# A change to a kernel

A Trainium2 kernel in Tile. Each change is traced through the code before it is run; then its result is given, and at the end why.

## The inputs

From the reference program:

~~~python
D_MODEL = 1024
BATCH = 1
SEQ = 256
DEPTH = 1
GRID_W = 64
CTX_LEN = 256
ATT_HEADS = 8
ATT_KV_HEADS = 2
ATT_GROUP = ATT_HEADS // ATT_KV_HEADS
ATT_HEAD_DIM = 64
ATT_WIDTH = ATT_HEADS * ATT_HEAD_DIM
ATT_KV_WIDTH = ATT_KV_HEADS * ATT_HEAD_DIM
WINDOW = 128
BLOCK = 128
ROPE_BASE = 10000.0
HG_WIDTH = D_MODEL // 2
HG_EXPAND = 128
HG_HEADS = HG_WIDTH // HG_EXPAND
CHUNK = 64
D_FF = 2816
N_MOD = 9
IN_WIDTH = ATT_WIDTH + 2 * ATT_KV_WIDTH + 5 * HG_WIDTH + 2 * D_MODEL
EPS = 1e-6
NEG_INF = -1e30
DEPTH_2 = 2
N_AB_LAYERS = (DEPTH_2 + 1) // 2
N_C_LAYERS = DEPTH_2 // 2
RW_HEADS = 8
RW_HEAD_DIM = 64
RW_DIM = RW_HEADS * RW_HEAD_DIM
DECAY_LORA = 64
ICLR_LORA = 64
GATE_LORA = 128
RW_COLS = 3 * RW_DIM + 2 * DECAY_LORA + 2 * ICLR_LORA + GATE_LORA
RW_SPLITS = (RW_DIM, 2 * RW_DIM, 3 * RW_DIM, 3 * RW_DIM + DECAY_LORA, 3 * RW_DIM + 2 * DECAY_LORA,
             3 * RW_DIM + 2 * DECAY_LORA + ICLR_LORA, 3 * RW_DIM + 2 * DECAY_LORA + 2 * ICLR_LORA)
def setup_inputs(seed=0):
    out = dict(first_inputs(seed))
    for name, value in second_inputs(seed + 1).items():
        if name != "x":
            out[name + "_2"] = value
    return out
def setup_inputs(seed=0):
    import zlib
    import numpy as np
    out = dict(_drawn_inputs(seed))
    spreads = {}
    factors = {'norm_pre': 3.459,
     'norm_post': 3.553,
     'attn_sink': 8.0,
     'hgrn_lb_bwd': 2.862,
     'hgrn_norm': 7.136,
     'norm1_g_2': 2.855,
     'rw_w2_2': 3.354,
     'rw_ln_w_2': 3.634,
     'rw_ln_b_2': 3.663,
     'mla_g_qa_2': 6.811,
     'mla_g_kva_2': 3.649,
     'mla_g_q_2': 8.0,
     'mla_g_k_2': 8.0,
     'gqa_g_q_2': 6.496,
     'gqa_g_k_2': 8.0}
    for name, (base, spread) in spreads.items():
        noise = np.random.default_rng([zlib.crc32(name.encode()), seed]).standard_normal(out[name].shape)
        drawn = base * np.exp(spread * noise) if base else spread * noise
        out[name] = jnp.asarray(drawn.astype(out[name].dtype))
    for name, factor in factors.items():
        out[name] = (out[name] * factor).astype(out[name].dtype)
    return out
~~~

## The kernel

This version passes the check below. Parts that the changes do not touch are left out, as marked.

~~~python
import contextlib
import itertools
import math
import numpy as np
import concourse.bass as bass
import concourse.tile as tile
from concourse import mybir
F32 = mybir.dt.float32
BF16 = mybir.dt.bfloat16
F32R = mybir.dt.float32r
I32 = mybir.dt.int32
U32 = mybir.dt.uint32
AF = mybir.ActivationFunctionType
OP = mybir.AluOpType
AX = mybir.AxisListType
PSUM = bass.MemoryType.PSUM
D = 1024
T = 256
FF = 2816
EPS = 1e-6
RW = 1920
NE = 16
# ... lines 23 to 25 left out
def _consts():
    i = np.arange(128)
    s, t = i[:, None], i[None, :]
    same = (s // 64) == (t // 64)
# ... lines 30 to 66 left out
    rows = []
# ... lines 68 to 76 left out
    cs = np.concatenate(rows, 1).astype(np.float32)
# ... lines 78 to 84 left out
class _HT:
    def __init__(self, net, nk, ntok, name, t=None):
        self.per = 1024 // ntok
        self.tiles = [[(t or net.t)(min(self.per, nk - k), ntok, dt=F32R, name=f"{name}_{z}") for k in range(0, nk, self.per)]
                      for z in "hl"]
    def part(self, z, k, c0, n):
        return self.tiles[z][k // self.per][:, k % self.per, c0:c0 + n]
    def pair(self, k, c0, n):
        return self.part(0, k, c0, n), self.part(1, k, c0, n)
    def both(self, k, nk, c0, n):
        a = k % self.per
        return [self.tiles[z][k // self.per][:, a:a + nk, c0:c0 + n] for z in (0, 1)]
class _Net:
    def __init__(self, tc, io, dbg=None):
        self.tc, self.nc, self.io, self.dbg = tc, tc.nc, io, dbg or {}
        self.slots = None
        self.fill = self.wx = None
        self.wn = {"raw": 0, "hi": 0}
    def pool(self, name, bufs=1, **kw):
        return self.tc.tile_pool(name=name, bufs=bufs, **kw)
    @contextlib.contextmanager
    def phase(self, name, **counts):
        with self.pool(name, reuse_waits="tile") as p:
            before, self.slots = self.slots, (p, dict(dict(s=32, h=8, q=4, b=8, f=8), **counts))
            yield self.slots
            self.slots = before
# ... lines 111 to 118 left out
    def t(self, *shape, dt=F32, name="t"):
        p, counts = self.slots
        n = int(np.prod(shape))
        for size, key in ((32, "s"), (128, "h"), (256, "q"), (520, "b"), (1024, "f")):
            if n <= size:
                return p.tile([128, *shape], dt, name=name, tag="sl_" + key, bufs=counts[key])
        raise ValueError(shape)
    def ht(self, nk, ntok, name, t=None):
        return _HT(self, nk, ntok, name, t)
    def rows(self, name):
        return [self.t(1024, name=f"{name}{i}") for i in range(2)]
    def acc(self, name="acc"):
        return self.ps.tile([128, 512], F32, name=name, tag="acc", bufs=4)
    def sm(self, name="sm"):
        return self.ps.tile([128, 512], F32, name=name, tag="sm", bufs=4)
    def dram(self, shape, dt, name):
        return self.tc.dram_tile(shape, dt, name=name)
    def dma(self, out, in_):
        return self.nc.sync.dma_start(out=out, in_=in_)
    def mm(self, out, lhsT, rhs, start=True, stop=True):
        self.nc.tensor.matmul(out, lhsT=lhsT, rhs=rhs, start=start, stop=stop)
    def mm3(self, out, l, r, start, stop):
        mm = self.nc.tensor.matmul
        mm(out, lhsT=l[0], rhs=r[0], start=start, stop=False)
        mm(out, lhsT=l[0], rhs=r[1], start=False, stop=False)
        mm(out, lhsT=l[1], rhs=r[0], start=False, stop=stop)
    def tr(self, out, in_):
        self.nc.tensor.transpose(out, in_, self.ident[:in_.shape[0], :in_.shape[0]])
    def act(self, out, in_, f=AF.Copy, **kw):
        self.nc.scalar.activation(out, in_, f, **kw)
    def cp(self, out, in_):
        self.nc.vector.tensor_copy(out=out, in_=in_)
    def tt(self, out, a, b, op, e=None):
        (e or self.nc.vector).tensor_tensor(out=out, in0=a, in1=b, op=op)
    def ts(self, out, a, s1, s2, op0, op1=None, e=None):
        kw = dict(op1=op1) if op1 is not None else {}
        (e or self.nc.vector).tensor_scalar(out=out, in0=a, scalar1=s1, scalar2=s2, op0=op0, **kw)
    def stt(self, out, a, s, b, op0, op1, **kw):
        self.nc.vector.scalar_tensor_tensor(out=out, in0=a, scalar=s, in1=b, op0=op0, op1=op1, **kw)
    def red(self, out, in_, op=OP.add):
        self.nc.vector.tensor_reduce(out=out, in_=in_, axis=AX.X, op=op)
    def split(self, parts, src, e=None):
        self.act(parts[0], src)
        self.tt(parts[1], src, parts[0], OP.subtract, e)
    def rsqrt(self, ss, n, eps):
        m = ss.shape[1]
        t, r = self.t(m, name="rs_t"), self.t(m, name="rs_r")
        self.ts(t, ss, 1.0 / n, eps, OP.mult, OP.add)
        self.tt(r, t, self.mhalf[:, :m], OP.pow, e=self.nc.gpsimd)
        return r
    def row_rms(self, x, n, eps=EPS):
        ss = self.t(1, name="rms_ss")
        self.act(self.junk[:, :n], x, AF.Square, accum_out=ss)
        return self.rsqrt(ss, n, eps)
    def diag(self, r):
        dg = self.t(128, name="diag")
        self.ts(dg, self.ident, r, None, OP.mult)
        return dg
    def w_pool(self, n, extra):
        self.wn[n] += 1
        base = WBUFS[n]
        if self.wx is None or self.wn[n] % (base + extra) < base:
# ... lines 181 to 187 stand in the diff
        parts = [p.tile([128, *raw.shape[1:]], F32R, name=f"w_{z}", tag=f"w_{z}", bufs=n) for z in ("hi", "lo")]
        self.split(parts, raw, e)
        return parts
    def w(self, ap, a, b, e=None):
        raw = self.w_raw(a, b)
        self.dma(raw, ap.rearrange("(k p) f -> p k f", p=128))
        return self.w_split(raw, e)
    def w_by(self, w, e):
        return lambda k0, kn, c0, n: self.w(w[k0 * 128:(k0 + kn) * 128, c0:c0 + n], kn, n, e)
    def w_cat(self, wg, wu):
        def load(k0, kn, c0, n):
            raw = self.w_raw(kn, 512)
            for i, w in enumerate((wg, wu)):
                self.dma(raw[:, :, i * 256:(i + 1) * 256], w[k0 * 128:(k0 + kn) * 128, :].rearrange("(k p) f -> p k f", p=128))
            return self.w_split(raw)
# ... lines 203 to 206 left out
    def setup(self, es):
        nc, io = self.nc, self.io
        c = self.cpool = es.enter_context(self.pool("cpool"))
        self.ps = es.enter_context(self.pool("ps", space=PSUM))
        self.wp = es.enter_context(self.pool("wp"))
        names, _ = _consts()
        tri = c.tile([128, len(names), 128], F32, name="tri")
        self.dma(tri, io["k_tri"].rearrange("n p f -> p n f"))
        self.k = {n: tri[:, i, :] for i, n in enumerate(names)}
        self.ident = self.k["ident"]
        self.ident_r = c.tile([128, 128], F32R, name="ident_r")
        self.cp(self.ident_r, self.ident)
        self.ksm = c.tile([128, 32], F32, name="ksm")
        self.dma(self.ksm, io["k_small"])
# ... lines 221 to 223 left out
        self.cp(self.id64[0:64], self.ident[0:64, 0:64])
        self.cp(self.id64[64:128], self.ident[64:128, 64:128])
        self.junk = c.tile([128, 1024], BF16, name="junk")
        self.rw = [c.tile([128, 8, 16], F32R, name=f"rw{z}") for z in "hl"]
        self.tokr = c.tile([128, 4, 2], F32R, name="tokr")
        self.vT = c.tile([128, 128], F32, name="vT")
        with self.phase("setup", h=3):
# ... lines 231 to 246 left out
            sv = self.t(128, name="sv")
# ... lines 248 to 262 left out
    def ada(self, pool, which, w, bias, boff, ncols, tag, groups):
        rows = self.dram([2, ncols], F32, f"ada_{tag}")
        for g in range((ncols + 2047) // 2048):
            c0 = g * 2048
            nch = min(4, (ncols - c0) // 512)
            ps = self.sm()
            for k in range(8):
                raws = []
                for c2 in range(nch // 2):
                    raw = self.w_raw(2, 512)
# ... lines 273 to 295 left out
        for _ in range(n):
# ... lines 297 to 310 left out
    def gate(self, groups, j, v, post=None, scale=1.0):
        out = self.t(1024, name="gate")
        rows = groups[0][0]
        self.dma(out, _rep(rows, 128, v * rows.shape[1] + j * 1024, 1024))
        if post is not None:
            gp = self.t(1024, name="gate_post")
            self.dma(gp, _rep(post[0], 128, post[1], 1024))
            self.stt(out, out, scale, gp, OP.mult, OP.mult)
        return out
    def norm_T(self, groups, name="h"):
        tiles, cols = [], []
        for xs, gs, sh in groups:
            c0 = len(tiles) * 128
            for x in xs:
                tiles.append((x, self.diag(self.row_rms(x, D))))
            cols.append((c0, len(tiles) * 128, gs, sh))
        n = len(tiles) * 128
        ht = self.ht(8, n, name)
        for kk in range(8):
            ps = self.sm()
            for i, (x, dg) in enumerate(tiles):
                self.mm(ps[:, i * 128:(i + 1) * 128], x[:, kk * 128:(kk + 1) * 128], dg)
            h = self.t(n, name="nt_h")
            hi, lo = ht.pair(kk, 0, n)
            for c0, c1, gs, sh in cols:
                self.act(hi[:, c0:c1], ps[:, c0:c1], AF.Identity, scale=gs[:, kk:kk + 1], bias=sh[:, kk:kk + 1])
                self.ts(h[:, c0:c1], ps[:, c0:c1], gs[:, kk:kk + 1], sh[:, kk:kk + 1], OP.mult, OP.add)
            self.tt(lo, h, hi, OP.subtract, self.nc.gpsimd if kk % 2 else None)
        return ht
    def post(self, x, y, G, norm=True):
        if norm:
            self.stt(y, y, self.row_rms(y, D), G, OP.mult, OP.mult)
        else:
            self.tt(y, y, G, OP.mult)
        self.tt(x, x, y, OP.add)
    def transpose_split(self, rows, nk, name):
        ht = self.ht(nk, 256, name)
        for k2 in range(0, nk, 2):
            ps = self.sm()
            for a in range(2):
                for i in range(2):
                    self.tr(ps[:, (a * 2 + i) * 128:(a * 2 + i + 1) * 128], rows(i, k2 + a))
            self.split(ht.both(k2, 2, 0, 256), ps.rearrange("p (a t) -> p a t", a=2))
# ... lines 354 to 359 stand in the diff
            for k0 in range(0, kt, step):
# ... lines 361 to 372 stand in the diff
                    use(i, c0, n, ps[i, c0])
    def to_rows(self, y):
        def use(i, c, n, ps):
            self.cp(y[i][:, c:c + n], ps[:, :n])
        return use
    def ffn512(self, ht, w_in, w_out, y):
        gsz = 4
        for g0 in range(0, 22, gsz):
            fs = list(range(g0, min(22, g0 + gsz)))
            a_t = self.ht(len(fs), 512, "f_a")
            for f0 in fs[::2]:
                pg = {}
                for u in range(2):
                    for f in (f0, f0 + 1):
                        pg[f, u] = self.acc()
                    for kh in range(2):
# ... lines 389 to 391 left out
                        for f in (f0, f0 + 1):
                            o = (f - f0) * 128
                            for k in range(4):
                                kk = kh * 4 + k
                                self.mm3(pg[f, u], (wt[0][:, k, o:o + 128], wt[1][:, k, o:o + 128]),
                                         ht.pair(kk, 0, 512), kk == 0, kk == 7)
                for f in (f0, f0 + 1):
# ... lines 399 to 401 left out
                    self.split(a_t.pair(f - g0, 0, 512), a)
            for dh in range(2):
                po = [self.acc() for _ in range(4)]
                for i0 in range(0, len(fs), 2):
                    wt = self.w(w_out[fs[i0] * 128:fs[i0] * 128 + 256, dh * 512:(dh + 1) * 512], 2, 512)
                    self.tick()
                    for j in range(2):
                        i = i0 + j
                        for t in range(4):
                            self.mm3(po[t], a_t.pair(i, t * 128, 128), (wt[0][:, j, :], wt[1][:, j, :]), i == 0, i == len(fs) - 1)
# ... lines 412 to 452 left out
    def attend(self, npair, q_of, k_of, v_of, nk, scale, o_t, ok, sink=None, mask=None):
        nkt = nk // 128
        for pr in range(npair):
            po = self.sm("po")
            pts = [self.t(nkt, 256, name="at_pt") for _ in range(2)]
            for par, pt in enumerate(pts):
                h = 2 * pr + par
                for qt in range(2):
                    s = self.acc("at_s")
                    self.mm(s[:, :nk], q_of(h, qt), k_of(h))
                    if mask is not None:
                        c0, m = mask(qt)
# ... lines 465 to 489 left out
    def rope(self, out, x, cs, nh, hd, view=None):
        q = hd // 4
        a, b = self.t(nh, hd, name="ro_a"), self.t(nh, hd, name="ro_b")
        self.tt(a, x, cs[:, None, 0:hd].to_broadcast([128, nh, hd]), OP.mult)
        xv = x.rearrange("p h (g s q) -> p h g s q", g=2, s=2)
        bv = b.rearrange("p h (g s q) -> p h g s q", g=2, s=2)
        sv = cs[:, None, hd:2 * hd].rearrange("p o (g s q) -> p o g s q", g=2, s=2)
        for s in range(2):
            self.tt(bv[:, :, :, s, :], xv[:, :, :, 1 - s, :], sv[:, :, :, s, :].to_broadcast([128, nh, 2, q]), OP.mult)
        view = view or (lambda z: z)
        self.tt(out, view(a), view(b), OP.add)
    def head_norm(self, x, nh, hd, gain):
        t = self.t(nh, hd, name="hn_t")
        self.act(t, x, AF.Square)
        ss = self.t(nh, name="hn_ss")
        self.red(ss, t)
        r = self.rsqrt(ss, hd, EPS)
        self.tt(x, x, r[:, :, None].to_broadcast([128, nh, hd]), OP.mult)
        self.tt(x, x, gain[:, None, :].to_broadcast([128, nh, hd]), OP.mult)
    def lower_bounds(self):
        io = self.io
# ... lines 511 to 531 left out
    def mixer1(self, ht):
        nc, io = self.nc, self.io
# ... lines 534 to 541 left out
        sq, hg, q, gs = [], [], [], []
        def use(i, c, n, ps):
# ... lines 544 to 574 left out
        for d in range(2):
            cols = slice(d * 512, d * 512 + 512)
# ... lines 577 to 591 left out
        qT = self.t(4, 256, name="hqT")
        kT = [self.t(4, 256, name="hkT") for _ in range(2)]
# ... lines 594 to 617 left out
        for d in range(2):
# ... lines 619 to 627 left out
            for li, h in enumerate((128, 64, 32, 16, 8, 4, 2, 1, 0)):
                if h:
                    x = self.t(4, 256, name="hx")
                    nb = 1024 // (2 * h)
# ... lines 632 to 674 left out
        cs = self.t(2, 192, name="cs")
# ... lines 676 to 678 left out
        qr = [self.t(8, 64, name="qr") for _ in range(2)]
        kr = [self.t(2, 64, name="kr") for _ in range(2)]
# ... lines 681 to 687 left out
        ps = self.sm()
# ... lines 689 to 694 left out
        for _ in self.attend(4, lambda h, qt: aqT[64 * (h // 4):64 * (h // 4) + 64, h % 4, qt * 128:(qt + 1) * 128],
                    lambda h: akT[64 * (h // 4):64 * (h // 4) + 64, :],
                    lambda h, kt: kv[kt][:, 128 + 64 * (h // 4):192 + 64 * (h // 4)],
                    512, 0.125, o_t, 0, sink=sink, mask=mask):
# ... lines 699 to 730 left out
        ps = self.sm()
# ... lines 732 to 736 left out
        for src, n, s1, s2 in (("rw_mu_2", 15, -1.0, 1.0), ("rw_mu_2", 15, 0.5, 0.0), ("rw_k_a_2", 4, -1.0, 1.0),
                               ("mla_g_q_2", 2, 1.0, 0.0)):
# ... lines 739 to 750 left out
    def proj_T(self, ht, w, kt, blocks, use):
        for j in range(0, len(blocks), 2):
            pair = blocks[j:j + 2]
# ... lines 754 to 760 left out
        ps = self.sm()
# ... lines 762 to 766 left out
    def head_spread(self, r):
        rb = self.t(8, 64, name="hs_r")
        self.cp(rb, r[:, :, None].to_broadcast([128, 8, 64]))
        ps = self.sm()
# ... lines 771 to 776 left out
    def mixer_ab(self, ht, keep, is_x):
        nc, io = self.nc, self.io
# ... lines 779 to 781 left out
        def mixed(blocks, dst):
            def use(pair, ps):
# ... lines 784 to 825 left out
        for _ in la:
            self.tick(1)
        w_out = io["ab_w_out_2"][0]
        part = [self.t(1024, name="ab_part") for _ in range(2)]
        def use_y(i, c, n, ps):
            self.tt(part[i][:, c:c + n], ps[:, :n], part[i][:, c:c + n], OP.add)
        both = [[(0, 512), (512, 512)]]
# ... lines 833 to 836 left out
    def rwkv(self, hf, mixed, LO, sg, a2, g2, keep, is_x, orw):
# ... lines 838 to 852 left out
        kk = self.t(2, 256, name="ab_kk")
# ... lines 854 to 858 left out
        ps = self.head_spread(rr)
# ... lines 860 to 895 left out
        self.tt(ks, ks, R, OP.mult, e=pool)
        def v8(z):
            return z.rearrange("p (x t) -> p x t", x=8)
        def mk(d, l, kept):
# ... lines 900 to 1007 left out
        ps = self.sm()
# ... lines 1009 to 1013 left out
        ps = self.sm()
# ... lines 1015 to 1019 left out
        sq = self.t(2, 256, name="ab_sq")
# ... lines 1021 to 1032 left out
    def mla(self, ht, keep, is_x, om):
        nc, io = self.nc, self.io
# ... lines 1035 to 1039 left out
        kr = []
        def use(pair, ps):
            for a, (c0, n) in enumerate(pair):
# ... lines 1043 to 1052 left out
                sq, f = self.t(256, name="la_sq"), self.t(256, name="la_f")
# ... lines 1054 to 1078 left out
        def use_kv(i, c, n, ps):
            pv_ = ps.rearrange("p (h d) -> p h d", h=4)
            h0 = c // 128
# ... lines 1082 to 1084 left out
        self.proj(lat[1], (0, 128), io["mla_w_kv_up_2"][0], 256, [[(0, 512), (512, 512)]], use_kv)
        yield
        if is_x:
            cs = self.t(2, 192, name="cs")
            self.dma(cs, io["k_cs"].rearrange("(a p) f -> p a f", p=128))
            tb = []
            for n in ("mla_g_q_2", "mla_g_k_2"):
                g, t = self.row(n, 64, 32), self.t(2, 64, name="csg")
                for i in range(2):
                    self.tt(t[:, i, 0:32], cs[:, i, 128:160], g, OP.mult)
                    tv, sv, gv = [z.rearrange("p (g s q) -> p g s q", g=2, s=2) for z in (t[:, i, 32:64], cs[:, i, 160:192], g)]
                    for s in range(2):
                        self.tt(tv[:, :, s, :], sv[:, :, s, :], gv[:, :, 1 - s, :], OP.mult)
                tb.append(t)
        qT = [self.t(4, 256, name="mla_qT") for _ in range(2)]
        kTn = [self.t(4, 256, name="mla_kT") if is_x else self.zp.tile([128, 4, 256], F32, name=f"mla_kT{z}") for z in range(2)]
        for i in range(2):
            self.cp(ks[i][:, :, 64:96], kr[0][:, i, None, :].to_broadcast([128, 8, 32]))
            for z, (x_, dst) in enumerate(((qs[i], qT), (ks[i], kTn))):
                t = self.t(8, 96, name="hn_t")
                self.act(t, x_, AF.Square)
                ss = self.t(8, name="hn_ss")
                self.red(ss, t)
                r = self.rsqrt(ss, 96, EPS)
                self.tt(x_, x_, r[:, :, None].to_broadcast([128, 8, 96]), OP.mult, e=pool if z else None)
                if is_x:
                    self.rope(x_[:, :, 64:96], x_[:, :, 64:96], tb[z][:, i, :], 8, 32)
                g = col(("mla_g_q_2", 1.0) if is_x else "mla_g_q_2", z)
                for h2 in range(2):
                    ps = self.sm()
                    for h in range(4):
                        self.tr(ps[0:96, h * 128:(h + 1) * 128], x_[:, 4 * h2 + h, :])
                    self.act(dst[h2][0:96, :, i * 128:(i + 1) * 128], ps[0:96].rearrange("p (h t) -> p h t", h=4), scale=g[0:96])
            yield
        keep.setdefault("v", []).extend(vv)
        keep.setdefault("kT", []).append(kTn)
        nk = 256 * len(keep["kT"])
        keys = {}
        def k_of(h):
            if nk == 256:
                return kTn[h // 4][0:96, h % 4, :]
            if h not in keys:
                t = keys[h] = self.t(512, name="mla_kk")
                for z in range(2):
                    nc.gpsimd.tensor_copy(out=t[0:96, z * 256:(z + 1) * 256], in_=keep["kT"][z][h // 4][0:96, h % 4, :])
# ... lines 1130 to 1136 stand in the diff
        cs = self.t(2, 192, name="cs")
        self.dma(cs, io["k_cs"].rearrange("(a p) f -> p a f", p=128))
        q = [[self.t(8, 64, name="gq_q") for _ in range(2)] for _ in range(2)]
        k = [self.t(4, 64, name="gq_k") for _ in range(4)]
        v = [self.t(4, 64, name="gq_v") for _ in range(4)]
        def use(i, c, n, ps):
            pv = ps.rearrange("p (h d) -> p h d", h=8)
            if c < 1024:
                self.cp(q[i][c // 512], pv)
# ... lines 1146 to 1180 stand in the diff
            return slice(b, b + 64)
        for _ in self.attend(8, lambda h, qt: qT[h // 8][rows(h), h % 4, qt * 128:(qt + 1) * 128],
                    lambda h: kT[h // 8][rows(h), :], lambda h, kt: v[kt][:, h // 4, :], 512, 0.125, o_t, 0):
            pass
        y = self.rows("y")
        self.proj(o_t, (0, 128), io["gqa_w_out_2"][0], D, [[(0, 512), (512, 512)]], self.to_rows(y))
        return y
    def route(self, ht, n):
        nc, io = self.nc, self.io
        rb = self.row("router_b_2", 0, 16)
        p0 = self.sm()
        for k in range(8):
            self.mm3(p0[0:16, :n * 128], [r[:, k, :] for r in self.rw], ht.pair(k, 0, n * 128), k == 0, k == 7)
        lT = self.t(n * 128, name="ro_lT")
        self.cp(lT[0:16], p0[0:16, :n * 128])
        ps = self.sm()
        for i in range(n):
            self.tr(ps[:, i * 16:(i + 1) * 16], lT[0:16, i * 128:(i + 1) * 128])
# ... lines 1199 to 1201 left out
        self.tt(b, sc, rb[:, None, :].to_broadcast([128, n, 16]), OP.add)
# ... lines 1203 to 1207 left out
        self.red(gs.rearrange("p t g -> p (t g)"), pr, OP.max)
        def first(oh, vals, m, order):
            kv = key[:, :, :m]
            self.red(mx, vals, OP.max)
            self.tt(kv, vals, mx[:, :, None].to_broadcast([128, n, m]), OP.is_equal)
            self.tt(kv, kv, order[:, None, :].to_broadcast([128, n, m]), OP.mult)
            self.red(mx, kv, OP.max)
            self.tt(oh, kv, mx[:, :, None].to_broadcast([128, n, m]), OP.is_equal)
        first(sg, gs, 4, self.ksm[:, 16:20])
        self.ts(sg, sg, 1.0, 1e30, OP.subtract, OP.mult)
        self.tt(bq, bq, sg.rearrange("p t g -> p (t g)")[:, :, None].to_broadcast([128, n * 4, 4]), OP.add)
        ohs, ws = [], []
        for j in range(2):
            oh, w = self.t(n, 16, name="ro_oh"), self.t(n, name="ro_wt")
            first(oh, b, 16, self.ksm[:, 0:16])
            if j == 0:
                self.stt(b, oh, -1e31, b, OP.mult, OP.add)
            self.tt(key, oh, sc, OP.mult)
            self.red(w, key)
            ohs.append(oh)
            ws.append(w)
        den = self.t(n, name="ro_den")
        self.tt(den, ws[0], ws[1], OP.add)
        nc.vector.reciprocal(out=den, in_=den)
# ... lines 1232 to 1238 stand in the diff
            got[i] = ps
        self.proj(ht, toks, self.w_cat(wg, wu), D, [[(0, 512)]], use1)
        m = len(toks)
        a_t = self.ht(2, m * 128, "ga_a", t)
        rows = []
        for i in range(m):
            s, a = t(256, name="ga_s"), t(256, name="ga_m")
            self.act(s, got[i][:, :256], AF.Silu)
            self.tt(a, s, got[i][:, 256:], OP.mult)
            rows.append(a)
        yield
        for i in range(m):
            ps = self.sm()
# ... lines 1252 to 1257 stand in the diff
        nc, io = self.nc, self.io
        n = len(xs)
        ntok = n * 128
        nb = cap // 128
        tag = f"{l}{cap}"
# ... lines 1263 to 1270 stand in the diff
            for z in range(2):
                r = slice(z * 512, (z + 1) * 512)
                if pick:
                    for j in range(2):
                        ps = self.sm()
                        for k in range(4):
                            self.mm(ps[:, k * 128:(k + 1) * 128], ht.part(j, 4 * z + k, i * 128, 128), self.ident_r)
                        (self.cp if j else self.act)(row[j][:, r], ps)
                    continue
                ps = self.sm()
                for k in range(4):
                    for j, part in enumerate(ht.pair(4 * z + k, i * 128, 128)):
                        self.mm(ps[:, k * 128:(k + 1) * 128], part, self.ident_r, j == 0, j == 1)
                self.act(row[:, r], ps)
# ... lines 1285 to 1358 stand in the diff
                                             in_offset=bass.IndirectOffsetOnAxis(ap=idx[e * nb + b], axis=0))
                kn = min(4, et.per)
                for k0 in range(0, 8, kn):
                    ps = self.sm()
                    for k in range(kn):
                        self.tr(ps[:, k * 128:(k + 1) * 128], hg[:, (k0 + k) * 128:(k0 + k + 1) * 128])
                    self.split(et.both(k0, kn, b * 128, 128), ps[:, :kn * 128].rearrange("p (k t) -> p k t", k=kn))
            yield
# ... lines 1367 to 1392 stand in the diff
                yg = self.t(1024, name="mo_yg")
                nc.gpsimd.indirect_dma_start(out=yg, out_offset=None, in_=yd,
                                             in_offset=bass.IndirectOffsetOnAxis(ap=slot[j][:, i:i + 1], axis=0))
                if j == 0:
                    self.act(t, yg, scale=ws[j][:, i:i + 1])
                else:
                    self.stt(t, yg, ws[j][:, i:i + 1], t, OP.mult, OP.add)
            self.tt(t, t, G[i], OP.mult)
            self.tt(xs[i], xs[i], t, OP.add)
    def run(self, out):
        nc, io = self.nc, self.io
        with contextlib.ExitStack() as es:
            self.setup(es)
            rp = es.enter_context(self.pool("rp"))
            save = self.dram([4, 128, D], F32, "save")
# ... lines 1408 to 1415 left out
            def ada2(l, mods):
                return self.ada(mods, 1, io["ada_w_2"][l], io["ada_b_2"], l * 6 * D, 6 * D, f"b{l}", m2[l])
            with self.pool("mods1", side="right") as mods1:
                m1 = []
                ada1 = self.ada(mods1, 0, io["w_ada"][0], io["b_ada"], 0, 9 * D, "a", m1)
# ... lines 1421 to 1423 left out
                def gate1(j, v, sc):
                    return self.gate(m1, 3 * j + 2, v, (io["norm_post"], j * D), sc)
                with self.pool("rc", side="right") as rc:
                    xc = load("ctx", rc, "xc")
                    with self.modulating(), self.phase("p1", f=20, b=8):
                        while not m1:
                            next(ada1)
                        self.fill = itertools.chain(ada1, ada2(0, mods2))
                        ht = self.norm_T([(x,) + pre1(0, 0), (xc,) + pre1(0, 1)])
                        y = self.rows("y") + self.rows("yc")
                        self.ffn512(ht, io["ffn1_w_in"][0], io["ffn1_w_out"][0], y)
                        self.drain()
                        for v, ts_ in ((0, x), (1, xc)):
                            G = gate1(0, v, 0.5)
# ... lines 1438 to 1442 left out
                    with self.phase("p2", f=16, b=22):
                        ht = self.norm_T([(x,) + pre1(1, 0), (xc,) + pre1(1, 1)])
                        y = self.mixer1(ht)
                        G = gate1(1, 0, 1.0)
# ... lines 1447 to 1450 left out
                def pre2(l, j, v):
                    return self.pre(m2[l], 3 * j, 3 * j + 1, v, (n1, n2)[j] + 8 * l)
# ... lines 1453 to 1465 left out
                with self.phase("p3", s=8, h=2, q=2, f=4, b=6) as p3:
                    ht = self.norm_T([(x,) + pre1(2, 0)])
                    self.fill = self.within(p3, self.ffn256(ht, io["ffn2_w_in"][0], io["ffn2_w_out"][0], x))
                    with self.phase("ab1", f=10, b=20, q=8, h=6, s=24):
# ... lines 1470 to 1474 left out
                        yc, G = ab(ctx2(), 1)
                        xc = ctx2()
                        for i in range(2):
                            self.post(xc[i], yc[i], G, False)
                            self.dump(f"l00{i}", xc[i])
                            self.dma(save[2 + i], xc[i])
                    self.drain()
                    G = gate1(2, 0, 0.5)
                    for i in range(2):
                        t = self.t(1024, name="x_was")
                        self.dma(t, save[i])
                        self.stt(x[i], x[i], self.row_rms(x[i], D), G, OP.mult, OP.mult)
                        self.tt(x[i], x[i], t, OP.add)
                        self.dump(f"x3{i}", x[i])
            with self.modulating(), self.phase("ab0", f=13, b=23, q=9, h=6, s=24):
                self.fill = ada2(1, mods2)
                y, G = ab(x, 0)
                self.drain()
                for i in range(2):
                    self.post(x[i], y[i], G, False)
# ... lines 1495 to 1497 left out
            xc = [rp.tile([128, 1024], F32, name=f"c{i}") for i in range(2)]
            for i in range(2):
                self.dma(xc[i], save[2 + i])
            full = rp.tile([128, 2], F32, name="full")
            self.rest(pre2, gate2, x, xc, out, (128, 128), full)
            with self.phase("flag"):
                m, mi = self.t(1, name="fl_m"), self.t(1, dt=I32, name="fl_i")
                self.red(m, full, OP.max)
                self.cp(mi, m)
                fullest = nc.values_load(mi[0:1, 0:1], min_val=0, max_val=4 * 128)
                with self.tc.If(fullest > 128):
                    for i, t in enumerate(x + xc):
                        self.dma(t, save[i])
                    self.rest(pre2, gate2, x, xc, out, (512, 256))
    def rest(self, pre2, gate2, x, xc, out, caps, full=None):
        u = "" if full is not None else "z"
        first = full is not None
        with self.phase("mo0" + u, **(dict(f=11, b=7, q=3, h=5) if first else dict(f=24, b=6, q=3))), \
                (self.pool("wx0", reuse_waits="tile") if first else contextlib.nullcontext()) as self.wx:
            def gates(l, vs):
                for v in vs:
                    g = gate2(l, 1, v)
                    yield g
                    yield g
            self.moe(0, x + xc, [(x,) + pre2(0, 1, 0), (xc,) + pre2(0, 1, 1)], lambda: gates(0, (0, 1)), caps[0],
                     full[:, 0:1] if full is not None else None)
            for i in range(2):
# ... lines 1525 to 1533 stand in the diff
                self.dump(f"l1{i}", x[i])
        with self.phase("mo1" + u, **(dict(f=9, b=10, h=5) if first else dict(f=18, b=6))), \
                (self.pool("wx1", reuse_waits="tile") if first else contextlib.nullcontext()) as self.wx:
            self.moe(1, x, [(x,) + pre2(1, 1, 0)], lambda: gates(1, (0,)), caps[1], full[:, 1:2] if full is not None else None)
        self.wx = None
        for i in range(2):
            self.dma(out[0, i * 128:(i + 1) * 128, :], x[i])
_INS = ["x", "c", "ctx", "c_ctx", "w_ada", "b_ada", "norm_pre", "norm_post", "ffn1_w_in", "ffn1_w_out",
        "ffn2_w_in", "ffn2_w_out", "mix_w_in", "attn_sink", "hgrn_lb_fwd", "hgrn_lb_bwd", "hgrn_norm",
        "w_o_attn", "w_o_hgrn", "w_out", "c_2", "ctx_2", "c_ctx_2", "ada_w_2", "ada_b_2", "norm1_g_2",
        "norm2_g_2", "ab_w_in_2", "ab_w_out_2", "rw_mu_2", "rw_w0_2", "rw_w2_2", "rw_a0_2", "rw_a2_2",
        "rw_k_k_2", "rw_k_a_2", "rw_r_k_2", "rw_g2_2", "rw_ln_w_2", "rw_ln_b_2", "mla_g_qa_2",
        "mla_w_q_up_2", "mla_g_kva_2", "mla_w_kv_up_2", "mla_g_q_2", "mla_g_k_2", "gqa_w_in_2",
        "gqa_w_out_2", "gqa_g_q_2", "gqa_g_k_2", "router_w_2", "router_b_2", "moe_w_gate_2", "moe_w_up_2",
        "moe_w_down_2", "shared_w_gate_2", "shared_w_up_2", "shared_w_down_2"]
def kernel(**inputs):
    import concourse.bacc as bacc
    from concourse.bass_utils import run_bass_kernel_spmd
    nc = bacc.Bacc("TRN2", target_bir_lowering=False, num_devices=1)
    arrays, io = {}, {}
    data = {n: np.ascontiguousarray(inputs[n]) for n in _INS}
    data.update(_consts()[1])
    for name, a in data.items():
        arrays[f"in_{name}"] = a
        io[name] = nc.dram_tensor(f"in_{name}", a.shape, mybir.dt.from_np(a.dtype), kind="ExternalInput").ap()
    out = nc.dram_tensor("out_0", (1, T, D), F32, kind="ExternalOutput").ap()
# ... lines 1560 to 1563 left out
~~~

## The check

Each version is built for the chip and then run in the instruction-level simulator with its race detector on. The run must end, and the outputs must be finite and agree with the reference within bounds. A version can fail by a data race, a semaphore race, a deadlock, NaN or inf, wrong values, a read of memory that it has not written, or a refusal by the build. The simulator fills memory that was never written with NaN and refuses most reads of bytes that still belong to an earlier tile. Tile gives a tile its slot at its first write; tiles of one tag take their slots in the order in which the code first writes them, while other ready work may be reordered; a deadlock over slots is found when the kernel is built.

## Change 1, to the kernel above

~~~diff
--- before.py
+++ after.py
@@ -181,7 +181,7 @@
             return self.wp, base
         return self.wx, extra
     def w_raw(self, a, b):
-        p, n = self.w_pool("raw", 3)
+        p, n = self.w_pool("raw", 5)
         return p.tile([128, a, b], F32, name="w_raw", tag="w_raw", bufs=n)
     def w_split(self, raw, e=None):
         p, n = self.w_pool("hi", 1)
@@ -354,6 +354,7 @@
         return ht
     def proj(self, ht, toks, w, K, chunks, use, kofs=0):
         kt = K // 128
+        toks = [t if isinstance(t, tuple) else (ht, t) for t in toks]
         for grp in chunks:
             ps = {}
             step = max(1, min(kt, 1024 // max(n for _, n in grp)))
@@ -361,12 +362,12 @@
                 kn = min(step, kt - k0)
                 for c0, n in grp:
                     wt = w(k0, kn, c0, n) if callable(w) else self.w(w[k0 * 128:(k0 + kn) * 128, c0:c0 + n], kn, n)
-                    for i, tcol in enumerate(toks):
+                    for i, (src, tcol) in enumerate(toks):
                         if k0 == 0:
                             ps[i, c0] = self.acc()
                         for k in range(kn):
                             kk = k0 + k
-                            self.mm3(ps[i, c0][:, :n], ht.pair(kofs + kk, tcol, 128),
+                            self.mm3(ps[i, c0][:, :n], src.pair(kofs + kk, tcol, 128),
                                      (wt[0][:, k, :], wt[1][:, k, :]), kk == 0, kk == kt - 1)
             for c0, n in grp:
                 for i in range(len(toks)):
@@ -1130,7 +1131,7 @@
             return keys[h][0:96, :]
         yield from self.attend(4, lambda h, qt: qT[h // 4][0:96, h % 4, qt * 128:(qt + 1) * 128], k_of,
                     lambda h, kt: keep["v"][kt][:, h, :], nk, 96 ** -0.5, om, 0)
-    def gqa(self, ht):
+    def gqa(self, ht, hc):
         nc, io = self.nc, self.io
         w = io["gqa_w_in_2"][0]
         gq, gk = self.row("gqa_g_q_2", 0, 64), self.row("gqa_g_k_2", 0, 64)
@@ -1146,35 +1147,60 @@
             else:
                 self.cp(k[i], pv[:, 0:4])
                 self.act(v[i], pv[:, 4:8])
-        self.proj(ht, (0, 128, 256, 384), w, D, [[(1024, 512)]], use)
-        self.proj(ht, (0, 128), w, D, [[(0, 512), (512, 512)]], use)
-        qr, kr = {}, []
-        for i in range(4):
-            self.head_norm(k[i], 4, 64, gk)
-            if i < 2:
-                kr.append(self.t(4, 64, name="gq_kr"))
-                self.rope(kr[i], k[i], cs[:, i, 0:128], 4, 64)
-                for z in range(2):
-                    self.head_norm(q[i][z], 8, 64, gq)
-                    qr[i, z] = self.t(8, 64, name="gq_qr")
-                    self.rope(qr[i, z].rearrange("p (g s) d -> p s g d", s=2), q[i][z],
-                              cs[:, i, 0:128], 8, 64, lambda u: u.rearrange("p (s g) d -> p s g d", s=2))
-            else:
-                kr.append(k[i])
-        qT = [self.t(4, 256, name="gq_qT") for _ in range(2)]
-        kT = [self.t(512, name="gq_kT") for _ in range(2)]
-        for z in range(2):
+        tb = []
+        for g in (gq, gk):
+            t = self.t(2, 2, 64, name="gq_tb")
+            for i in range(2):
+                self.tt(t[:, i, 0], cs[:, i, 0:64], g, OP.mult)
+                tv, sv, gv = [z.rearrange("p (g s q) -> p g s q", g=2, s=2) for z in (t[:, i, 1], cs[:, i, 64:128], g)]
+                for s in range(2):
+                    self.tt(tv[:, :, s, :], sv[:, :, s, :], gv[:, :, 1 - s, :], OP.mult)
+            tb.append(t.rearrange("p i u d -> p i (u d)"))
+        both = [(ht, 0), (ht, 128), (hc, 0), (hc, 128)]
+        def norm(xs, nh):
+            ss = self.t(len(xs) * nh, name="gq_ss")
+            for j, x in enumerate(xs):
+                sq = self.t(nh, 64, name="gq_sq")
+                self.act(sq, x, AF.Square)
+                self.red(ss[:, j * nh:(j + 1) * nh], sq)
+            r = self.rsqrt(ss, 64, EPS)
+            for j, x in enumerate(xs):
+                self.tt(x, x, r[:, j * nh:(j + 1) * nh, None].to_broadcast([128, nh, 64]), OP.mult)
+        qT, kT = {}, []
+        def turn_q(z):
+            norm([q[0][z], q[1][z]], 8)
+            qr = []
+            for i in range(2):
+                qr.append(self.t(8, 64, name="gq_qr"))
+                self.rope(qr[i].rearrange("p (g s) d -> p s g d", s=2), q[i][z],
+                          tb[0][:, i], 8, 64, lambda u: u.rearrange("p (s g) d -> p s g d", s=2))
+            qT[z] = self.t(4, 256, name="gq_qT")
             for a2 in range(2):
                 ps = self.sm()
                 for a in range(2):
                     for i in range(2):
                         h0 = 4 * a2 + 2 * a
-                        self.tr(ps[:, (a * 2 + i) * 128:(a * 2 + i + 1) * 128], qr[i, z][:, h0:h0 + 2, :].rearrange("p h d -> p (h d)"))
+                        self.tr(ps[:, (a * 2 + i) * 128:(a * 2 + i + 1) * 128], qr[i][:, h0:h0 + 2, :].rearrange("p h d -> p (h d)"))
                 self.act(qT[z][:, 2 * a2:2 * a2 + 2, :], ps.rearrange("p (a t) -> p a t", a=2))
+        self.proj(ht, (0, 128), w, D, [[(0, 512)]], use)
+        turn_q(0)
+        self.proj(None, both, w, D, [[(1024, 512)]], use)
+        norm(k, 4)
+        kr = []
+        for i in range(4):
+            kr.append(self.t(4, 64, name="gq_kr"))
+            if i < 2:
+                self.rope(kr[i], k[i], tb[1][:, i], 4, 64)
+            else:
+                self.tt(kr[i], k[i], gk[:, None, :].to_broadcast([128, 4, 64]), OP.mult)
+        for z in range(2):
             ps = self.sm()
             for i in range(4):
                 self.tr(ps[:, i * 128:(i + 1) * 128], kr[i][:, 2 * z:2 * z + 2, :].rearrange("p h d -> p (h d)"))
+            kT.append(self.t(512, name="gq_kT"))
             self.cp(kT[z], ps)
+        self.proj(ht, (0, 128), w, D, [[(512, 512)]], use)
+        turn_q(1)
         o_t = self.ht(8, 256, "gq_o")
         def rows(h):
             b = 64 * ((h // 4) % 2)
@@ -1232,7 +1258,7 @@
         for w in ws:
             self.tt(w, w, den, OP.mult)
         return ohs, ws
-    def gated(self, ht, toks, wg, wu, wd, use, t=None):
+    def gated(self, ht, toks, wg, wu, wd, use, t=None, late=False):
         t = t or self.t
         got = {}
         def use1(i, c, n, ps):
@@ -1252,6 +1278,8 @@
             for f in range(2):
                 self.tr(ps[:, f * 128:(f + 1) * 128], rows[i][:, f * 128:(f + 1) * 128])
             self.split(a_t.both(0, 2, i * 128, 128), ps[:, :256].rearrange("p (f t) -> p f t", f=2))
+        if late:
+            yield
         chunks = [[(0, 512), (512, 512)]] if m <= 2 else [[(0, 512)], [(512, 512)]]
         self.proj(a_t, [i * 128 for i in range(m)], self.w_by(wd, self.nc.gpsimd), 256, chunks, use)
     def moe(self, l, xs, groups, G, cap, full=None):
@@ -1263,8 +1291,49 @@
         ht = self.norm_T(groups, "mo_ht")
         pick = nb == 1 and n == 2
         hd = None if pick else self.dram([ntok, D], F32, f"mo_hd{tag}")
-        G = list(G())
         yd = self.dram([NE * cap, D], F32, f"mo_yd{tag}")
+        ohs, ws = self.route(ht, n)
+        mk, rk = self.t(n, 16, name="mo_mk"), self.t(n, 16, name="mo_rk")
+        self.tt(mk, ohs[0], ohs[1], OP.add)
+        ps = self.sm()
+        for i in range(n):
+            for j in range(i + 1):
+                self.mm(ps[:, i * 16:(i + 1) * 16], self.k["us"] if j == i else self.k["ones"], mk[:, j, :], j == 0, j == i)
+        if full is not None:
+            for j in range(n):
+                self.mm(ps[:, n * 16:(n + 1) * 16], self.k["ones"], mk[:, j, :], j == 0, j == n - 1)
+            self.red(full, ps[:, n * 16:(n + 1) * 16], OP.max)
+        eb = self.t(16, name="mo_eb")
+        self.ts(eb, self.ksm[:, 0:16], -float(cap), 16.0 * cap, OP.mult, OP.add)
+        self.ts(rk, ps[:, :n * 16].rearrange("p (t e) -> p t e", t=n), float(cap - 1), None, OP.min)
+        self.tt(rk, rk, eb[:, None, :].to_broadcast([128, n, 16]), OP.add)
+        slot = [self.t(n, dt=I32, name="mo_slot") for _ in range(2)]
+        sf, rq = self.t(n, name="mo_sf"), self.t(n, 16, name="mo_rq")
+        self.stt(rq, ps[:, :n * 16].rearrange("p (t e) -> p t e", t=n), 1.0, mk, OP.add, OP.mult)
+        self.ts(rq, rq, 1.0, None, OP.subtract)
+        idx, hots = [], {}
+        def pick_out(z):
+            pi = None if pick else self.sm()
+            for b in range(nb):
+                rb = rq[:, :, 4 * z:4 * z + 4]
+                if b:
+                    rb = self.t(n, 4, name="mo_rb")
+                    self.ts(rb, rq[:, :, 4 * z:4 * z + 4], 128.0 * b, None, OP.subtract)
+                hot = []
+                for i in range(n):
+                    hot.append(self.t(4, 128, dt=F32R, name="mo_hot"))
+                    hots[z, i] = hot[i]
+                    self.tt(hot[i], rb[:, i, :, None].to_broadcast([128, 4, 128]),
+                            self.k["iota"][:, None, :].to_broadcast([128, 4, 128]), OP.is_equal)
+                for e in range(0 if pick else 4):
+                    for i in range(n):
+                        c = 2 * (e * nb + b)
+                        self.mm(pi[:, c:c + 2], hot[i][:, e, :], self.tokr[:, i, :], i == 0, i == n - 1)
+            if not pick:
+                it = self.t(4 * nb, dt=I32, name="mo_idx")
+                self.cp(it, pi[:, :8 * nb].rearrange("p (c u) -> p c u", u=2)[:, :, 0])
+                idx.extend(it[:, c:c + 1] for c in range(4 * nb))
+        pick_out(0)
         rows = []
         for i in range(n):
             row = [self.t(1024, dt=F32R, name="mo_rows") for _ in range(2)] if pick else self.t(1024, name="mo_row")
@@ -1285,74 +1354,36 @@
             rows.append(row)
             if not pick:
                 self.dma(hd[i * 128:(i + 1) * 128, :], row)
-        ohs, ws = self.route(ht, n)
-        mk, rk = self.t(n, 16, name="mo_mk"), self.t(n, 16, name="mo_rk")
-        self.tt(mk, ohs[0], ohs[1], OP.add)
-        ps = self.sm()
-        for i in range(n):
-            for j in range(i + 1):
-                self.mm(ps[:, i * 16:(i + 1) * 16], self.k["us"] if j == i else self.k["ones"], mk[:, j, :], j == 0, j == i)
-        if full is not None:
-            for j in range(n):
-                self.mm(ps[:, n * 16:(n + 1) * 16], self.k["ones"], mk[:, j, :], j == 0, j == n - 1)
-            self.red(full, ps[:, n * 16:(n + 1) * 16], OP.max)
-        eb = self.t(16, name="mo_eb")
-        self.ts(eb, self.ksm[:, 0:16], -float(cap), 16.0 * cap, OP.mult, OP.add)
-        self.ts(rk, ps[:, :n * 16].rearrange("p (t e) -> p t e", t=n), float(cap - 1), None, OP.min)
-        self.tt(rk, rk, eb[:, None, :].to_broadcast([128, n, 16]), OP.add)
-        slot = [self.t(n, dt=I32, name="mo_slot") for _ in range(2)]
-        sf, rq = self.t(n, name="mo_sf"), self.t(n, 16, name="mo_rq")
-        self.stt(rq, ps[:, :n * 16].rearrange("p (t e) -> p t e", t=n), 1.0, mk, OP.add, OP.mult)
-        self.ts(rq, rq, 1.0, None, OP.subtract)
-        idx = []
-        hots = {}
-        for z in range(4):
-            pi = self.sm()
-            for b in range(nb):
-                rb = rq[:, :, 4 * z:4 * z + 4]
-                if b:
-                    rb = self.t(n, 4, name="mo_rb")
-                    self.ts(rb, rq[:, :, 4 * z:4 * z + 4], 128.0 * b, None, OP.subtract)
-                hot = []
-                for i in range(n):
-                    hot.append(self.t(4, 128, dt=F32R, name="mo_hot"))
-                    hots[z, i] = hot[i]
-                    self.tt(hot[i], rb[:, i, :, None].to_broadcast([128, 4, 128]),
-                            self.k["iota"][:, None, :].to_broadcast([128, 4, 128]), OP.is_equal)
-                if pick:
-                    continue
-                for e in range(4):
-                    for i in range(n):
-                        c = 2 * (e * nb + b)
-                        self.mm(pi[:, c:c + 2], hot[i][:, e, :], self.tokr[:, i, :], i == 0, i == n - 1)
-            if pick:
-                continue
-            it = self.t(4 * nb, dt=I32, name="mo_idx")
-            self.cp(it, pi[:, :8 * nb].rearrange("p (c u) -> p c u", u=2)[:, :, 0])
-            idx += [it[:, c:c + 1] for c in range(4 * nb)]
-        for j in range(2):
-            self.tt(ohs[j], ohs[j], rk, OP.mult)
-            self.red(sf, ohs[j])
-            self.cp(slot[j], sf)
+        def find_slots():
+            for j in range(2):
+                self.tt(ohs[j], ohs[j], rk, OP.mult)
+                self.red(sf, ohs[j])
+                self.cp(slot[j], sf)
         def use_shared(i, c, w_, p):
             t = self.t(512, name="mo_sh")
             self.tt(t[:, :w_], p[:, :w_], G[i][:, c:c + w_], OP.mult)
             self.tt(xs[i][:, c:c + w_], xs[i][:, c:c + w_], t[:, :w_], OP.add)
         shared = self.gated(ht, [i * 128 for i in range(n)], io["shared_w_gate_2"][l], io["shared_w_up_2"][l],
-                            io["shared_w_down_2"][l], use_shared)
+                            io["shared_w_down_2"][l], use_shared, late=True)
         def own(*shape, dt=F32, name="t"):
-            return self.wx.tile([128, *shape], dt, name=name, bufs=2)
+            return self.wx.tile([128, *shape], dt, name=name, bufs=4 if pick and name[:4] == "mo_e" else 2)
         t = own if nb == 1 else self.t
+        ets = {}
         def expert(e):
-            et = self.ht(8, cap, "mo_e", t)
-            for k0 in range(0, 8 if pick else 0, 4):
-                for j, part in enumerate(et.both(k0, 4, 0, 128)):
-                    ps = self.sm()
-                    for k in range(4):
-                        c = slice((k0 + k) * 128, (k0 + k + 1) * 128)
-                        for i in range(n):
-                            self.mm(ps[:, k * 128:(k + 1) * 128], rows[i][j][:, c], hots[e // 4, i][:, e % 4, :], i == 0, i == n - 1)
-                    (self.cp if j else self.act)(part, ps.rearrange("p (k t) -> p k t", k=4))
+            if not pick:
+                ets[e] = self.ht(8, cap, "mo_e", t)
+            elif e % 2 == 0:
+                ets[e] = ets[e + 1] = self.ht(8, 256, "mo_e", t)
+                for k0 in range(0, 8, 2):
+                    for j, part in enumerate(ets[e].both(k0, 2, 0, 256)):
+                        ps = self.sm()
+                        for k in range(2):
+                            c = slice((k0 + k) * 128, (k0 + k + 1) * 128)
+                            for i in range(n):
+                                self.mm(ps[:, k * 256:(k + 1) * 256], rows[i][j][:, c],
+                                        hots[e // 4, i][:, e % 4:e % 4 + 2, :].rearrange("p e t -> p (e t)"), i == 0, i == n - 1)
+                        (self.cp if j else self.act)(part, ps.rearrange("p (k t) -> p k t", k=2))
+            et = ets.pop(e)
             for b in range(0 if pick else nb):
                 hg = t(1024, name="mo_hg")
                 nc.gpsimd.indirect_dma_start(out=hg, out_offset=None, in_=hd,
@@ -1367,26 +1398,36 @@
             yr = [t(1024, name="mo_yr") for _ in range(nb)]
             def use(i, c, n_, p):
                 (self.act if c else self.cp)(yr[i][:, c:c + n_], p[:, :n_])
-            yield from self.gated(et, [b * 128 for b in range(nb)], io["moe_w_gate_2"][l, e], io["moe_w_up_2"][l, e],
+            cols = [e % 2 * 128] if pick else [b * 128 for b in range(nb)]
+            yield from self.gated(et, cols, io["moe_w_gate_2"][l, e], io["moe_w_up_2"][l, e],
                                   io["moe_w_down_2"][l, e], use, t)
             for b in range(nb):
                 nc.scalar.dma_start(out=yd[e * cap + b * 128:e * cap + (b + 1) * 128, :], in_=yr[b])
         if nb > 1:
-            for g in [shared] + [expert(e) for e in range(NE)]:
-                for _ in g:
+            for z in range(1, 4):
+                pick_out(z)
+            find_slots()
+            for _ in range(2):
+                next(shared)
+            for e in range(NE):
+                for _ in expert(e):
                     pass
         else:
-            next(shared)
-            live = []
+            live = [shared]
             for e in range(NE + 2):
                 if e < NE:
                     live.append(expert(e))
-                if e == 1:
-                    for _ in shared:
-                        pass
+                if e < NE and e % 4 == 1 and e < 13:
+                    pick_out(e // 4 + 1)
+                if e == 2:
+                    live.remove(shared)
+                    find_slots()
                 for g in live[::-1]:
                     if next(g, self) is self:
                         live.remove(g)
+        G = list(G())
+        for _ in shared:
+            pass
         for i in range(n):
             t = self.t(1024, name="mo_t")
             for j in range(2):
@@ -1525,9 +1566,8 @@
                 self.dump(f"m0x{i}", x[i])
                 self.dump(f"m0c{i}", xc[i])
         self.wx = None
-        with self.phase("gq" + u, f=18, b=16, q=11):
-            ht = self.norm_T([(x,) + pre2(1, 0, 0), (xc,) + pre2(1, 0, 1)])
-            y = self.gqa(ht)
+        with self.phase("gq" + u, f=18, b=16, q=18):
+            y = self.gqa(self.norm_T([(x,) + pre2(1, 0, 0)]), self.norm_T([(xc,) + pre2(1, 0, 1)]))
             G = gate2(1, 0, 0)
             for i in range(2):
                 self.post(x[i], y[i], G, False)
~~~

### Trace

1. The hunks in order.
- `w_raw`: extra count 3 to 5, tag `w_raw` in `wx0`/`wx1`.
- `proj`: `toks` may hold (source, column) pairs.
- `gqa`: takes two `_HT`s; gain folded into rope tables `tb`; `norm` over several tiles; Q halves projected around K/V. Tags s, h, q, b, f; PSUM acc and sm.
- `gated`: optional `late` yield after `a_t`.
- `moe`: `route` and ranks before the rows; `pick_out(z)` and `find_slots()` as functions; `G` built last; shared down projection last; with `pick`, `et` built per expert pair with `mo_e` bufs 4.
- `rest`: phase `gq` q 11 to 18, two `norm_T` calls.

2. `w_raw`. Selection is `self.wn[n] % (base + extra) < base`, with `extra` returned as bufs, so count and bufs stay equal. Up to [2,512] fp32 is 4 KiB, so +8 KiB per partition in each `wx` pool. `WBUFS` is in left-out lines, so no total follows from this.

3. `proj`. Integer tokens become `(ht, t)`. `src.pair(kofs + kk, tcol, 128)` reads the named source; `len(toks)` is unchanged. For `both`, i=0,1 read `ht` at 0,128 and i=2,3 read `hc` at 0,128, using four acc tiles out of four. `w` there is an access pattern, so `callable(w)` takes the DMA path and the `None` is never dereferenced.

4. Are the `_HT` indices legal with 256 tokens? `per` is 4, two tiles per half; kk=5 gives tile 1, row 1; kk=7 gives tile 1, row 3. Two such `_HT`s are 8 f tiles, the same number as one with 512 tokens (per 2, four tiles twice).

5. Rope tables. The old path gave a = (x·g)·cos and b[s] = (x·g)[1-s]·sin[s]. The new `t[:, i, 0]` is cos·g, and `tv[s] = sv[s]*gv[1-s]`. `rope` then multiplies `xv[1-s]` by that, which is the same product. `t.rearrange("p i u d -> p i (u d)")` puts cos at 0:64 and sin at 64:128, where `rope` reads `0:hd` and `hd:2*hd`. Context keys get `k*gk` with no rope, as before.

6. `norm`. For q, `ss` is 2·8=16 columns; for k, 4·4=16. Each slice `j*nh:(j+1)*nh` is written by `red` before `rsqrt` reads all 16. Does `self.mhalf[:, :m]` reach 16 columns? Its allocation is in left-out lines, and the printed callers pass 1 and 8. This stays open as an unseen width and cannot be charged as a fault.

7. `gq` slots. Tag q: k 4, v 4, `tb` 2, `gq_kr` 4, `ro_a`/`ro_b` 2 make 16 of 18; `gq_sq` at nh=4 comes before `kr`. Tag b (16): `cs`, at most four q tiles, `gq_sq`, two `gq_qr`, two rope scratch, two `kT`. Tag f (18): 8 for the sources, 2 `qT`, 4 `gq_o` make 14, leaving room for `at_pt`. Nothing waits on a later release. `use` with c=0 fills `q[i][0]` before `turn_q(0)`, and c=512 fills `q[i][1]` before `turn_q(1)`; k and v are filled before `norm(k, 4)`.

8. `moe` data order. `find_slots` overwrites `ohs` with `ohs*rk`. Who still needs the original? `mk` and `rq` were computed earlier, and `pick_out` reads only `rq` and constants. `slot` is read only after the expert loop. `ws` is not touched.

9. Pipeline with nb=1. Expert stages are A (et, yield), B (gate, yield), C (down). e=0: expert 0 A, shared stage 1. e=1: `pick_out(1)`, expert 1 A, expert 0 B, shared stage 2, stopping at the late yield. e=2: `live.remove(shared)` finds it, since it has not ended; then `find_slots`. `pick_out(2)` is at e=5 and `pick_out(3)` at e=9. Expert 4 needs group 1 at e=4, expert 8 group 2 at e=8, expert 12 group 3 at e=12; all are appended in time. e=17 runs expert 15's C. `idx` grows in z order, so `idx[e * nb + b]` is right.

10. Pairs (`pick`). Expert 0 writes `ets[0]=ets[1]`; N is 256 and `hots[e // 4, i][:, e % 4:e % 4 + 2, :]` uses 0:2 or 2:4. `both(k0, 2, 0, 256)` gives rows 0:2 or 2:4 of tile k0//4, and the two 256-column groups fill the bank. Each group's start and stop finish before the next group's start, so the Trainium skill's rule on a second `first_mm` in one bank (PSUM page) costs nothing. `cols=[e % 2 * 128]` takes the right half. Expert 1 pops the pair built one trip earlier.

11. `mo_e` slots. Each pair writes two `mo_e_h` and two `mo_e_l`; bufs 4 holds two pairs. Pair (4,5), built at e=4, needs pair (0,1), last read by expert 1 B at e=2. No cycle. The growth is 16 KiB in `wx1`, 24 KiB with the raw buffers. The whole sum needs `WBUFS` and left-out tiles, so it cannot be formed.

12. Does the long-lived shared `a_t` starve a tag? In `mo1` it is [2,256], two b slots of 10; hots add two per group, about two groups live, where all eight lived before. Tag f (9): source 4, rows 4, and `G` comes after the rows' last read. In `mo0`, n=4, `a_t` is [2,512], two f slots: source 8 plus 2 is 10 of 11, with `mo_row` freed by its DMA.

13. `mo0` q=3 against four shared tokens: a0, a1, s2 fill it, so a2 waits for a0's release by the shared transposes. What stands before those? Expert 1 A and group 1 take sm and free it by themselves; expert 0 B takes one acc, that of `got[0]`, free once a0 is written. The transposes need a0, an sm bank and f slots for `a_t`, none held by a2. The chain runs.

14. Tag h in `mo0` (5): `ohs` 2, `mk`, `rk`, `rq` make 5, and nothing printed takes h before `find_slots` frees three.

15. nb>1 path. All `pick_out` calls come first, then two `next(shared)`, ending at the late yield. `mo0z` f=24: source 8 (freeing), shared 2, et 8, hg, expert `a_t` 2, yr 4; sequential and releasable. `mo1z` b=6: shared 2, expert 2, then `mo_sh`. `own` is unused there, so `wx=None` does no harm.

16. `use_shared` closes over `G`, rebound by `G = list(G())` before `for _ in shared`. Gates give 4 entries for n=4 and 2 for n=2. `xs` is changed only after the norms have read it.

17. Weighing: no fault follows from the printed lines. The riskiest new access is the pair tile read at `e % 2 * 128`, closed by `ets[e] = ets[e + 1] = ...` on every even expert with release two trips ahead. What remains is SBUF space in `mo1` and the unseen width of `mhalf`. The forecast is a pass, with a build refusal for space as the main alternative.

Verdict before the run: it passes the check (chance of passing: 77 in 100).

### Result

The version passed the check.

## Why change 1 passed

A near version deadlocked:

~~~text
DeadlockException: Deadlock detected!
Tile w_hi_19451 (needed by I-19453, InstActivation from kernel.py::148) is waiting for a slot of tag 'w_hi' (without tag= or offset=, a tile's tag is its name) of pool 'wp' (bufs=2); all of that tag's slots are held by w_hi_19411, w_hi_19431.
Tile w_raw_19521 (needed by I-19522, InstDMACopy from kernel.py::137) is waiting for a slot of tag 'w_raw' (without tag= or offset=, a tile's tag is its name) of pool 'wp' (bufs=4); all of that tag's slots are held by w_raw_19449, w_raw_19467, w_raw_19485, w_raw_19503.
[cut]
~~~

From that version to this one:

~~~diff
--- before.py
+++ after.py
@@ -1567,5 +1567,5 @@
                 self.dump(f"m0c{i}", xc[i])
         self.wx = None
-        with self.phase("gq" + u, f=18, b=16, q=11):
+        with self.phase("gq" + u, f=18, b=16, q=18):
             y = self.gqa(self.norm_T([(x,) + pre2(1, 0, 0)]), self.norm_T([(xc,) + pre2(1, 0, 1)]))
             G = gate2(1, 0, 0)
~~~

The tightest place is tag `sl_q` in phase `"gq" + u`. `t()` sends any shape of 129 to 256 elements there. `gq_tb` (2·2·64), `gq_k`, `gq_v` and `gq_kr` (4·64) and the two scratch tiles of `rope` at nh=4 all have 256.

When the first K rope begins, two `gq_tb`, four `gq_k` and four `gq_v` are live, 10 slots. `tb[0]` must last until `turn_q(1)`, `tb[1]` until the K ropes, and `v` until `attend`. `ro_a` makes 11, `ro_b` 12.

With `q=11`, `ro_b` finds no slot. `ro_a` is released only after the final add, which also reads `ro_b`, and `k[0]` only after the products that write `ro_b`. `tb[0]` cannot be freed first either: `turn_q(1)` reads `q[i][1]`, which share tag `sl_b` with the `gq_kT` tiles and are first written after them, and `gq_kT` needs `kr`. That is a cycle. With `q=18`, even all 16 tiles fit, as do the brief `gq_sq` and `nt_h`, whose readers come soon.

The near version differs only in `q=11`. Its printed message names `w_hi` and `w_raw` of pool `wp`, not `sl_q`. Those are likely the weights of the output projection, `[[(0, 512), (512, 512)]]`, whose matmuls wait for `o_t` and so for the blocked rope: the tile numbers step by 20 twice and then by 18, as they do when two chunks each make two accumulators on the first pass. The part that could name `sl_q` is cut. The deciding rule comes from the code and the stated slot behaviour: a slot is taken at first write and kept until the last reader.

On a chip. No chip run of this version is shown, and a pass in the simulator leaves that open.

The trace in hindsight. The forecast was right. Step 7 decided it: its count "make 16 of 18" is right when recounted (4+4+2+4+2), and it covers the tag whose size separates the two versions. It did not work out the order of first writes, which shows 12 slots live at once at `ro_b` and so a failure at 11. It also left out `nt_h`, now 256 elements and in the same tag, though that is dead by then.

Step 6 is false in "the printed callers pass 1 and 8": the removed `self.head_norm(k[i], 4, 64, gk)` passed 4, and the new `norm` passes 16. Its open doubt about the width of `mhalf`, and step 17's about SBUF space, rested on left-out lines; the pass settles both for this build.

To carry over. When a change adds long-lived tiles or reshapes tiles so that they fall into another size tag, count the tiles of that tag that are live at the first write of each scratch tile, and compare with the phase's count.
